# A change to a kernel

A Trainium2 kernel in raw Bass. Each change is traced through the code before it is run; then its result is given, and at the end why.

## The inputs

From the reference program:

~~~python
D_MODEL = 1024
BATCH = 1
SEQ = 256
DEPTH = 4
GRID_W = 64
CTX_LEN = 256
N_MIXERS = 3
N_A = (DEPTH + 2) // 3
N_B = (DEPTH + 1) // 3
N_C = DEPTH // 3
D_FF = 2816
FFN_CONV = 3
A_HEADS = 16
A_KV_HEADS = 4
A_HEAD_DIM = 64
A_WINDOW = 128
A_BLOCK = 128
ROPE_BASE = 10000.0
B_HEADS = 8
B_HEAD_DIM = 128
B_CONV = 3
B_CHUNK = 64
C_HEADS = 4
C_KEY_DIM = 128
C_VAL_DIM = 256
C_GATE_RANK = 16
C_GATE_TAU = 16.0
C_CHUNK = 64
NORM_EPS = 1e-5
DN_ALPHA = (2 * DEPTH) ** 0.25
DN_BETA = (8 * DEPTH) ** -0.25
kernel_name = 'hybrid_interleaved_swa_gdn_gla_prefix_dit'
~~~

The reference program's inputs, by name, type and shape:

~~~text
x: float32 [1, 256, 1024]
c: float32 [1, 1024]
ctx: float32 [1, 256, 1024]
c_ctx: float32 [1024]
ada_w: float32 [4, 1024, 6144]
ada_b: float32 [4, 6144]
ln_g: float32 [4, 2, 1024]
ln_b: float32 [4, 2, 1024]
ffn_w_up: float32 [4, 1024, 5632]
ffn_conv_w: float32 [4, 3, 2816]
ffn_conv_b: float32 [4, 2816]
ffn_w_down: float32 [4, 2816, 1024]
attn_w_qkv: float32 [2, 1024, 1536]
attn_sink: float32 [2, 16]
attn_w_o: float32 [2, 1024, 1024]
gdn_w_in: float32 [1, 1024, 4128]
gdn_conv_w: float32 [1, 3, 3072]
gdn_a_log: float32 [1, 2, 8]
gdn_dt_bias: float32 [1, 2, 8]
gdn_norm_w: float32 [1, 128]
gdn_w_o: float32 [1, 1024, 1024]
gla_w_in: float32 [1, 1024, 3104]
gla_w_gate2: float32 [1, 2, 16, 512]
gla_gate_b: float32 [1, 2, 512]
gla_norm_w: float32 [1, 256]
gla_w_o: float32 [1, 1024, 1024]
~~~

## The kernel

This version passes the check below. Parts that the changes do not touch are left out, as marked.

~~~python
from contextlib import ExitStack, contextmanager
import numpy as np
import concourse.bass as bass
from concourse import mybir
ALU = mybir.AluOpType
ACT = mybir.ActivationFunctionType
AX = mybir.AxisListType
F32 = mybir.dt.float32
F32R = mybir.dt.float32r
U8 = mybir.dt.uint8
P = 128
D = 1024
# ... lines 13 to 15 left out
TOK = CTX + SEQ
TT = TOK // P
# ... lines 18 to 25 left out
PIECE = UNIT // 4
ADA_N = 512
# ... lines 28 to 36 left out
B_HEADS, B_HD = 8, 128
B_TAIL = 4 * B_HEADS
C_HEADS, C_KD, C_VD, C_RANK, C_TAU = 4, 128, 256, 16, 16.0
C_TAIL = 2 * C_RANK
C_K = C_HEADS * C_KD
LEVELS = (1, 2, 4, 8, 16, 32, 64)
NL = len(LEVELS)
# ... lines 44 to 53 left out
ROWS = (96, 96, 128, 128, 128, 112, 75)
STAT = ((4, 5, 6, 4), (0, 1, 2, 7))
K_ID, K_ONE, K_MEAN, K_TRI, K_TRIB, K_STR, K_STRB, K_ROT, K_AM = [P * i for i in range(9)]
# ... lines 57 to 99 left out
class Engine:
    def __init__(self, eng, own, gate):
        self.eng, self.own, self.gate = eng, own, gate
        self.at, self.turn = {}, None
    def skip(self, sem, n=1):
        k = sem.name
        self.at[k] = self.at.get(k, 0) + n
    def next(self, sem, n=1):
        self.skip(sem, n)
        v = self.at[sem.name]
        return v if self.turn is None else v + self.turn[0] * self.turn[1][sem.name]
    def step(self):
        self.skip(self.own)
        return 1
# ... lines 114 to 121 left out
        before = dict(self.at)
# ... lines 123 to 130 left out
def build(nc, a, out):
    with ExitStack() as ctx:
# ... lines 133 to 141 left out
        banks = ctx.enter_context(nc.psum_tensor("bank", [P, 8, 512], F32))
        bank = [banks[:, i, :] for i in range(8)]
        con = sb("con", [P, K_N])
        msk = sb("msk", [P, 2 * NL + 1, P], U8)
# ... lines 146 to 176 left out
        msk_f = sb("msk_f", [P, 2 * NL + 1, P], at=AR0 + (TT * D + ROWT * P) * 4)
# ... lines 178 to 204 left out
        bt = [[sb(f"b{n}{d}", [P, 4, P], at=U0 + (3 + 6 * d + i) * K4) for i, n in enumerate(("D", "E", "AT", "NL", "TT", "A"))]
# ... lines 206 to 211 left out
        zkk = sb("zkk", [P, 32, 32], at=Z0)
        zN = [sb(f"zN{d}", [P, ZF], at=Z0 + (2 + 2 * d) * K4) for d in range(2)]
        ztmp = sb("ztmp", [P, 2, 512], at=Z0 + 6 * K4)
        zT = [sb(f"zT{d}", [P, ZF], at=E0 + 2 * d * K4) for d in range(2)]
# ... lines 216 to 221 stand in the diff
        cvt = sb("cvt", [P, TT, C_HEADS * C_VD], at=AR0 + 8 * K4)
        cla = sb("cla", [P, TT, 2 * C_K], at=AR0 + 16 * K4)
        cAT = sb("cAT", [P, C_HEADS, TOK], at=AR0 + 24 * K4)
        ckl = sb("ckl", [P, C_HEADS, TT, P], at=AR0 + 28 * K4)
        cqe = sb("cqe", [P, C_HEADS, TOK], at=U0)
        cqf = sb("cqf", [P, 2, TOK], at=U0 + 4 * K4)
        ckf = sb("ckf", [P, 2, TOK], at=U0 + 6 * K4)
        co = sb("co", [P, KT, TOK], at=U0 + 8 * K4)
        cg = sb("cg", [P, KT, TOK], at=ADA0)
        cS = sb("cS", [P, C_HEADS, C_VD], at=LN0)
        cF = sb("cF", [P, 2, TOK], at=LN0 + 2 * K4)
        cb = sb("cb", [P, 2, TOK], at=LN0 + 4 * K4)
# ... lines 234 to 237 left out
        cel = sb("cel", [P, C_HEADS, TT], at=LN0 + 6 * K4 + 1536)
# ... lines 239 to 322 left out
        od_ready = sem("outputs_ready")
        s_done = sem("state_product_ready")
        bo_ready = sem("outputs_copied")
        st_upd = sem("states_updated")
# ... lines 327 to 343 left out
        cb_ready = sem("cumulated_copied")
        dx_ready = sem("exponents_ready")
        f_ready = sem("factors_ready")
        qf_ready = sem("factored_queries_ready")
        kf_ready = sem("factored_keys_ready")
        lv_ready = sem("level_product_ready")
        lv_used = sem("level_product_read")
        el_ready = sem("tile_decay_ready")
# ... lines 352 to 354 left out
        own = {e: sem(f"{e}_step") for e in ("sp", "act", "pe", "dve", "pool")}
# ... lines 356 to 372 left out
        KIND = ["attn", "gdn", "gla", "attn"]
# ... lines 374 to 379 left out
        quad = lambda t: t.rearrange("p (a b) -> p a b", a=4)
        ident = con[:, K_ID:K_ID + P]
# ... lines 382 to 388 left out
        def _(eng):
            sp = Engine(eng, own["sp"], gates["sp"])
            unit = [0]
            def load(src, ks=KT, shared=False):
# ... lines 393 to 399 left out
                dst = w_raw[:, s, :].rearrange("p (k n) -> p k n", k=ks)
                eng.dma_start(dst, src).then_inc(w_loaded[s], 16)
                unit[0] += 1
            def load_ada(n):
                if n >= ADA_FIRST + 2:
                    eng.wait_ge(ada_done, sp.next(ada_done))
                src = ada_half(0, n % 2, slice(n // 2 * ADA_N, (n // 2 + 1) * ADA_N))
# ... lines 407 to 425 left out
            for n in range(ADA_FIRST):
                if n >= ADA_SLOTS:
                    eng.wait_ge(ada_done, sp.next(ada_done))
                src = ada_half(0, n % 2, slice(n // 2 * ADA_N, (n // 2 + 1) * ADA_N))
                eng.dma_start(k4(ada_0[:, n % ADA_SLOTS, :]), src).then_inc(ada_0_loaded[n % ADA_SLOTS], 16)
            for l in range(LAYERS):
# ... lines 432 to 472 left out
                S = last(l)
# ... lines 474 to 494 left out
        def _(eng):
            pool = Engine(eng, own["pool"], gates["pool"])
            unit = [0]
            def split(n=1, pieces=4):
                for _ in range(n):
# ... lines 500 to 502 left out
                    for q in range(pieces):
# ... lines 504 to 506 left out
                        src = w_raw[:, s, q * PIECE:(q + 1) * PIECE]
                        eng.tensor_scalar(w_hi[:, q, :], src, 1.0, 0.0, ALU.mult, ALU.add).then_inc(pool.own, pool.step())
                        eng.wait_ge(pool.own, pool.count())
                        pool.stand()
                        eng.tensor_tensor(w_lo[:, q, :], src, w_hi[:, q, :].bitcast(F32), ALU.subtract).then_inc(w_split, 1)
                    pool.skip(w_done, 4 - pieces)
                    unit[0] += 1
            def new_x(l, w):
                for t in range(KT):
                    eng.wait_ge(uhi_ready, pool.next(uhi_ready))
                    T = toks(l)
                    eng.tensor_scalar(x[:, t, T], x[:, t, T], vec[:, LNG(l, w, t):LNG(l, w, t) + 1],
                                      vec[:, LNB(l, w, t):LNB(l, w, t) + 1], ALU.mult, ALU.add).then_inc(x_ready, 1)
            def delta_net():
                tri = (K_TRI, K_TRIB)
                wide = lambda k: con[:, k:k + P].unsqueeze(1).to_broadcast([P, 4, P])
# ... lines 523 to 527 left out
                for s in range(TT):
                    for hg in range(2):
                        if (s, hg) != (0, 0):
                            eng.wait_ge(s_done, pool.next(s_done, 2))
# ... lines 532 to 536 left out
                            eng.wait_ge(hn_ready, 8 + 4 * (hg + 1))
                        for d in range(2):
                            tl = s if d == 0 else s ^ 1
                            E = bt[d][1]
                            eng.wait_ge(e_ready, pool.next(e_ready))
# ... lines 542 to 547 stand in the diff
                        eng.wait_ge(f_ready, pool.next(f_ready))
                        if (d, n) == (0, 0):
# ... lines 550 to 557 stand in the diff
                        if v == 0:
                            ins = eng.tensor_tensor(cqe[:, h, :], cq[:, h, :], F, ALU.mult)
                        elif v == 1:
                            ins = eng.tensor_tensor(ckf[:, n % 2, :], ck[:, h, :], F, ALU.mult)
                        else:
                            b = LEVELS[NL + 1 - v]
                            part = lambda t: t.rearrange("p (n z b) -> p n z b", z=2, b=b)[:, :, 1 - d, :]
                            ins = eng.tensor_tensor(part(cqf[:, n % 2, :]), part(cq[:, h, :]), part(F), ALU.mult)
                        ins.then_inc(qf_ready, 1)
                        if v >= 2:
# ... lines 568 to 574 stand in the diff
                if KIND[l] == "attn":
                    split(5)
                if KIND[l] == "gdn":
                    split(15)
                    delta_net()
# ... lines 580 to 591 left out
        def _(eng):
            act = Engine(eng, own["act"], gates["act"])
            def make_u(l_aff, w, l):
                S = toks(l)
                for t in range(KT):
# ... lines 597 to 606 left out
                    eng.activation(u_hi[:, t, S], u32[:, t % 2, S], ACT.Copy).then_inc(uhi_ready, 1)
            first_u = [0]
            def attention(l):
                slot, T = l // 3, toks(l)
                qts = range(T.start // P, TT)
                for n in range(5):
                    eng.wait_ge(w_done, act.next(w_done, 4))
                    for m in range(2):
                        b = bank[(n % 2) * 2 + m]
                        dst, S = (aq[:, 2 * n + m, T], T) if n < 4 else (ak[:, m, :], slice(0, TOK))
                        eng.activation(dst, b[:, S], ACT.Copy).then_inc(q_copied, 1)
# ... lines 618 to 627 left out
                for i in range(len(pairs) + 4):
# ... lines 629 to 637 left out
                    if 0 <= i - 2 < len(pairs):
# ... lines 639 to 643 left out
                        eng.activation(apt[:, j % 3, :, 0:NK], banks[:, 4:6, 0:NK], ACT.Copy).then_inc(pts_ready, 1)
                    if i >= 5 and i % 2 == 1:
# ... lines 646 to 648 left out
                        eng.activation(u_hi[:, t, q * P:(q + 2) * P], bank[6][:, 0:256], ACT.Copy).then_inc(oh_ready, 1)
                act.skip(pv_done, len(pairs) // 2)
            def tail_hi():
                eng.wait_ge(tail_loaded, act.next(tail_loaded, 16))
                eng.activation(tw_hi[:], tw[:], ACT.Copy).then_inc(tail_h, 1)
            def delta_net():
                tail_hi()
                for p in range(17):
# ... lines 657 to 702 left out
                    if p == 6:
                        eng.wait_ge(kk32_ready, act.next(kk32_ready))
                        for m in range(2):
                            eng.activation(kkc[:, :, 16 * m:16 * m + 16].rearrange("p c t -> p t c"),
                                           bank[4 + m][:].rearrange("p (t c) -> p t c", c=32), ACT.Copy).then_inc(kkc_ready, 1)
                eng.wait_ge(sm_a, 6)
                eng.wait_ge(st_zero, act.next(st_zero))
                for s in range(TT):
                    for hg in range(2):
                        first = (s, hg) == (0, 0)
                        for d in range(2):
# ... lines 714 to 719 left out
                            for g in range(4):
                                R = slice(32 * g, 32 * g + 32)
# ... lines 722 to 726 left out
                        for d in range(2):
                            Dm, E = bt[d][0:2]
                            if not first:
                                eng.wait_ge(s_done, act.next(s_done))
# ... lines 731 to 733 left out
                        for d in range(2):
                            Am = bt[d][5]
                            eng.wait_ge(a_ready, act.next(a_ready))
                            for q in range(2):
                                S, T = slice(64 * q + 32 * d, 64 * q + 32 * d + 32), slice(64 * q + 32 - 32 * d, 64 * q + 64 - 32 * d)
                                ins = eng.activation(Am[T, :, S], quad(bank[3 * d][T, :])[:, :, S], ACT.Copy)
                            ins.then_inc(am_ready, 1)
                        for d in range(2):
                            Am = bt[d][5]
                            S, T = slice(64 * d, 64 * d + 64), slice(64 - 64 * d, 128 - 64 * d)
                            eng.wait_ge(a_ready, act.next(a_ready))
                            eng.activation(Am[T, :, S], quad(bank[3 * d][T, :])[:, :, S], ACT.Copy).then_inc(am_ready, 1)
                eng.wait_ge(ty_ready, act.next(ty_ready, 2))
                eng.wait_ge(s_done, act.next(s_done, 2))
                eng.wait_ge(st_upd, act.next(st_upd))
            def linear_attention():
                eng.wait_ge(tail_loaded, act.next(tail_loaded, 16))
                eng.activation(tw_hi[:], ctw[:], ACT.Copy).then_inc(tail_h, 1)
                for n in range(8):
                    eng.wait_ge(w_done, act.next(w_done, 4))
                    for m in range(2):
                        b = bank[(n % 2) * 2 + m]
                        if n < 2:
                            ins = eng.activation(cq[:, 2 * n + m, :], b[:], ACT.Copy, scale=C_KD ** -0.5)
                        elif n < 4:
                            ins = eng.activation(ck[:, 2 * n - 4 + m, :], b[:], ACT.Copy)
# ... lines 760 to 762 left out
                    if n in (2, 3):
# ... lines 764 to 769 left out
                        for i in range(4):
                            eng.activation(clg[:, i, :], clg[:, i, :], ACT.Exp, scale=-1.0).then_inc(act.own, act.step())
                        eng.wait_ge(act.own, act.count())
                        for i in range(4):
# ... lines 774 to 779 stand in the diff
                        B, F = bank[2 + h % 2][:], cF[:, n % 2, :]
                        if v > 0:
                            eng.wait_ge(dx_ready, act.next(dx_ready))
                        if v == 0:
                            if (d, h) > (0, 0):
                                eng.wait_ge(qf_ready, d * C_HEADS * (NL + 2) + n - 1)
                                eng.wait_ge(kf_ready, d * C_HEADS * NL + h * NL - 1)
                            eng.wait_ge(cum_ready, act.next(cum_ready))
# ... lines 788 to 796 stand in the diff
                        else:
# ... lines 798 to 805 stand in the diff
                    if i >= 4:
                        eng.wait_ge(hs_used, act.next(hs_used))
                    eng.activation(sq[:, i % 4, :], o[:, t, :], ACT.Square).then_inc(hs_ready, 1)
                act.skip(hs_used, 4)
# ... lines 810 to 812 left out
                for t in tiles:
                    eng.wait_ge(og2_ready, act.next(og2_ready))
                    eng.activation(u_hi[:, t, :], o[:, t, :], ACT.Copy).then_inc(oh_ready, 1)
            def load_ada(l, slot, c):
                eng.dma_start(k4(ada_w[:, slot, :]), ada_half(l, slot, bass.ds(c, ADA_N))).then_inc(ada_loaded[slot], 16)
            def norm_stats(l, w):
                S = toks(l)
                strips = slice(S.start // P * 32, P)
                eng.wait_ge(ms_ready, act.next(ms_ready))
                eng.activation(srow[strips, :], bank[STAT[w][0]][strips, 0:P], ACT.Copy).then_inc(mc_ready, 1)
# ... lines 823 to 827 left out
                act.skip(sq_used, 3)
# ... lines 829 to 838 left out
            for l in range(LAYERS):
                T = toks(l)
                if KIND[l] == "attn":
                    attention(l)
                if KIND[l] == "gdn":
                    delta_net()
                    eng.wait_ge(st_upd, act.next(st_upd, 16))
# ... lines 846 to 895 left out
                def g_hi(slot, gf, wait):
# ... lines 897 to 899 left out
                    eng.activation(gs_hi[:, slot, T], gf, ACT.Copy).then_inc(gs_h, 1)
# ... lines 901 to 915 left out
        def _(eng):
# ... lines 917 to 960 left out
            def attention(l):
                slot, T = l // 3, toks(l)
                qts = range(T.start // P, TT)
                def rotate(t, src):
                    if t >= 2:
                        eng.wait_ge(rot_used, pe.next(rot_used))
                    eng.matmul(bank[4 + t % 2][:, 0:SEQ], con[:, K_ROT:K_ROT + P], src, start=True, stop=True).then_inc(rot_ready, 1)
                for n in range(5):
                    column_unit(u_hi, u_lo, (0, 1) if n % 2 == 0 else (2, 3), T if n < 4 else slice(0, TOK),
                                first=u_tile if n == 0 else None)
# ... lines 971 to 1047 left out
            def o_tile(heads):
                def first(k):
# ... lines 1050 to 1052 left out
                return first
            def linear_attention():
                for n in range(8):
                    if n >= 2:
                        eng.wait_ge(q_copied, pe.next(q_copied, 2))
                    column_unit(u_hi, u_lo, (0, 1) if n % 2 == 0 else (2, 3), slice(0, TOK), first=u_tile if n == 0 else None)
# ... lines 1059 to 1063 left out
                    if n in (2, 3):
                        for i in range(4):
                            t, z = divmod(4 * (n - 2) + i, 2)
# ... lines 1067 to 1077 left out
                token_unit((4, 5, 6, 7))
                eng.wait_ge(v_ready, pe.next(v_ready, 4))
                def cumulate(d, h):
                    k = (K_TRI, K_TRIB)[d]
                    for t in range(TT):
# ... lines 1083 to 1134 stand in the diff
                    for n, (w, v) in enumerate(((tw_hi, u_lo), (tw_lo, u_hi), (tw_hi, u_hi))):
                        mm = eng.matmul(bank[7][0:B_TAIL, :], w[:, k, :], v[:, k, :], start=(k == 0 and n == 0), stop=(k == KT - 1 and n == 2))
                mm.then_inc(tail_done, 1)
            def norm_sums():
# ... lines 1139 to 1142 left out
            def norm_rows(first=False):
                if not first:
# ... lines 1145 to 1148 left out
            def values_turned(n):
                for m in range(2):
# ... lines 1151 to 1153 left out
                    for t in range(TT):
                        mm = eng.transpose(bank[6 + m][:, t * P:(t + 1) * P], bo[:, 2 * n + m, t * P:(t + 1) * P], ident)
                    mm.then_inc(tr_ready, 1)
            def delta_net():
                for p in range(16):
                    if 2 <= p < 10 or p >= 14:
                        eng.wait_ge(conv_done, pe.next(conv_done, 2))
                    elif p >= 10:
                        eng.wait_ge(gate_done, pe.next(gate_done, 2))
                    column_unit(u_hi, u_lo, (0, 1) if p % 2 == 0 else (2, 3), slice(0, TOK), first=u_tile if p == 0 else None)
                    if p == 0:
                        tail_rows()
                    if p == 1:
                        eng.wait_ge(tz_ready, pe.next(tz_ready))
                        for t in range(TT):
                            mm = eng.transpose(bank[6][:, t * B_TAIL:(t + 1) * B_TAIL], btz[:, t * P:(t + 1) * P], ident[0:B_TAIL, 0:B_TAIL])
# ... lines 1170 to 1173 left out
                    if 2 <= p <= 5 or p >= 14:
                        norm_rows(first=p in (2, 14))
# ... lines 1176 to 1185 left out
                    if p == 6:
                        eng.wait_ge(hn_ready, pe.next(hn_ready, 2))
                        eng.wait_ge(sm_b, pe.next(sm_b, 2))
                        for th in range(32):
                            tl, h = divmod(th, B_HEADS)
# ... lines 1191 to 1202 left out
                for s in range(TT):
                    for hg in range(2):
                        first = (s, hg) == (0, 0)
# ... lines 1206 to 1210 left out
                        for d in range(2):
                            if not first:
                                eng.wait_ge(st_upd, pe.next(st_upd))
# ... lines 1214 to 1225 left out
                        if first:
                            eng.wait_ge(st_upd, pe.next(st_upd))
                        for d in range(2):
                            if not first:
                                eng.wait_ge(bo_ready, pe.next(bo_ready))
# ... lines 1231 to 1307 left out
            def ada_turn(n, b=6):
                eng.wait_ge(ada_copied, pe.next(ada_copied))
                pe.stand()
                for m in range(4):
                    j = n * 4 + m
                    dst = bank[b][:, j * 2:j * 2 + 2] if isinstance(n, int) else bank[b][:, bass.ds(j * 2, 2)]
# ... lines 1314 to 1344 left out
            for t in range(ROWT):
                R = ROWS[t]
# ... lines 1347 to 1361 left out
            for l in range(LAYERS):
                T = toks(l)
# ... lines 1364 to 1372 left out
                for n in range(3):
# ... lines 1374 to 1376 left out
                    column_unit(u_hi, u_lo, (0, 1) if n % 2 == 0 else (2, 3), T,
                                first=o_tile(B_HEADS if KIND[l] == "gdn" else C_HEADS) if n == 0 and KIND[l] != "attn" else None)
# ... lines 1379 to 1455 left out
        def _(eng):
# ... lines 1457 to 1486 left out
            def u_low(l, t):
                S = toks(l)
# ... lines 1489 to 1503 left out
            def attention(l):
# ... lines 1505 to 1520 left out
                for i in range(len(pairs) + 5):
                    if i >= 6 and i % 2 == 0:
                        e = (i - 6) // 2
                        t, q = pairs[2 * e]
                        S = slice(q * P, (q + 2) * P)
# ... lines 1526 to 1593 left out
            def z_level(d, stage):
                N, U = (t[d][:, 0:1024].rearrange("p (i j) -> p i j", j=32) for t in (zN, zT))
# ... lines 1596 to 1604 left out
            def z_decays():
# ... lines 1606 to 1612 left out
                for d in range(2):
                    N = zN[d][:, 0:1024]
# ... lines 1615 to 1686 left out
            def delta_net():
# ... lines 1688 to 1734 left out
                eng.memset(bS[:], 0.0).then_inc(st_upd, 1)
                dve.skip(w_done, 64)
                for s in range(TT):
                    for hg in range(2):
# ... lines 1739 to 1759 left out
                        for d in range(2):
# ... lines 1761 to 1763 left out
                            eng.tensor_tensor(AT[:], AT[:], quad(bank[3 * d + 2][:]), ALU.mult).then_inc(at_ready, 1)
# ... lines 1765 to 1783 left out
                        for d in range(2):
                            TTm = bt[d][4]
                            i, o = slice(64 * d, 64 * d + 64), slice(64 - 64 * d, 128 - 64 * d)
                            eng.wait_ge(b_ready, dve.next(b_ready))
                            eng.tensor_copy(TTm[i, :, o], quad(bank[3 * d + 2][i, :])[:, :, o]).then_inc(t_ready, 1)
                        for d in range(2):
                            eng.wait_ge(tr_ready, dve.next(tr_ready))
                            eng.tensor_tensor(bt[d][3][:], quad(bank[3 * d + 1][:]), four(b_kd, d), ALU.mult).then_inc(kdm_ready, 1)
                        for d in range(2):
                            eng.wait_ge(ty_ready, dve.next(ty_ready))
                            eng.tensor_tensor(bt[d][5][:], quad(bank[3 * d][:]), four(b_beta, d), ALU.mult).then_inc(vn_ready, 1)
                        for d in range(2):
                            dst = bo[:, hs, tls[d] * P:(tls[d] + 1) * P]
                            eng.wait_ge(od_ready, dve.next(od_ready))
                            if s % 2 == 0:
                                eng.tensor_copy(dst, quad(bank[6 + d][:])).then_inc(bo_ready, 1)
                            else:
                                eng.tensor_tensor(dst, dst, quad(bank[6 + d][:]), ALU.add).then_inc(bo_ready, 1)
                            eng.wait_ge(s_done, dve.next(s_done))
                            for b in range(4):
                                c = col(d, b)
                                ins = eng.scalar_tensor_tensor(bS[:, d, hg * 4 + b, :], bS[:, d, hg * 4 + b, :], b_egl[:, tls[d], c:c + 1],
                                                               bank[3 * d + 2][:, C(b)], ALU.mult, ALU.add)
                            ins.then_inc(st_upd, 1)
                        dve.skip(t_ready, 4)
                eng.wait_ge(bo_ready, dve.next(bo_ready, 16))
                dve.skip(st_upd, 17)
            def linear_attention():
# ... lines 1812 to 1814 left out
                eng.tensor_tensor(tw_lo[:], ctw[:], tw_hi[:].bitcast(F32), ALU.subtract).then_inc(tail_ready, 1)
                eng.wait_ge(tail_done, dve.next(tail_done))
                eng.tensor_copy(clow[0:C_TAIL, :], bank[7][0:C_TAIL, :]).then_inc(low_ready, 1)
                for i in range(8):
                    t, z = divmod(i, 2)
                    eng.wait_ge(l1_ready, dve.next(l1_ready))
                    eng.scalar_tensor_tensor(cla[:, t, z * C_K:(z + 1) * C_K], bank[4 + i % 4][:], 0.0, clg[:, i % 4, :],
                                             ALU.min, ALU.subtract).then_inc(la_ready, 1)
                dve.skip(w_done, 32)
                for n in range(4):
# ... lines 1825 to 1891 stand in the diff
                        eng.wait_ge(hs_ready, dve.next(hs_ready))
                        eng.scalar_tensor_tensor(o[:, t, :], o[:, t, :], vec[:, nw + m:nw + m + 1], gate[:, t, :],
                                                 ALU.mult, ALU.mult).then_inc(og_ready, 1)
                eng.wait_ge(rt_ready, dve.next(rt_ready))
                eng.reciprocal(srow[:], srow[:]).then_inc(hr_ready, 1)
                eng.wait_ge(og_ready, dve.next(og_ready, KT))
                for i in range(len(heads) + 1):
# ... lines 1899 to 1902 left out
                    if i >= 1:
                        for t in heads[i - 1]:
                            eng.wait_ge(oh_ready, dve.next(oh_ready))
                            eng.tensor_tensor(u_lo[:, t, :], o[:, t, :], u_hi[:, t, :].bitcast(F32), ALU.subtract).then_inc(o_ready, 1)
            def fourth(s):
# ... lines 1908 to 1911 left out
                src = w_raw[:, s, 3 * PIECE:]
                eng.tensor_scalar(w_hi[:, 3, :], src, 1.0, 0.0, ALU.mult, ALU.add).then_inc(dve.own, dve.step())
                eng.wait_ge(dve.own, dve.count())
                dve.stand()
                eng.tensor_tensor(w_lo[:, 3, :], src, w_hi[:, 3, :].bitcast(F32), ALU.subtract).then_inc(w_fourth, 1)
            def norm(l, w, final=False):
                S = toks(l)
                mean = bank[STAT[w][2]][:, S]
                strips = slice(S.start // P * 32, P)
                eng.wait_ge(mean_ready, dve.next(mean_ready))
                for t in range(KT):
                    eng.tensor_tensor(x[:, t, S], x[:, t, S], mean, ALU.subtract).then_inc(c_ready, 1)
# ... lines 1924 to 1927 left out
                for t in range(KT + 1):
                    if t < KT:
                        ins = eng.tensor_tensor(x[:, t, S], x[:, t, S], rstd, ALU.mult)
                        ins.then_inc(own["dve"] if final else xh_ready, 1)
                        if final:
                            dve.skip(own["dve"])
# ... lines 1934 to 1937 left out
            eng.tensor_copy(msk[:], msk_f[:]).then_inc(dve.own, dve.step())
# ... lines 1939 to 1956 left out
            for l in range(LAYERS):
                T = toks(l)
# ... lines 1959 to 1983 left out
                U = unit_of_up
# ... lines 1985 to 1991 left out
                with dve.loop(FT // 2, per) as i:
                    if not more:
                        fourth((U + 1) % 2)
                    for m in range(2):
# ... lines 1996 to 1999 left out
                        S = seqs(l)
                        v3 = lambda t, lo, hi: t.rearrange("p (s n) -> p s n", s=2)[:, S[0]:S[-1] + 1, lo:hi]
                        eng.scalar_tensor_tensor(v3(cv[:, m, :], 1, 256), v3(bank[m][:], 0, 255), w0,
                                                          v3(cv[:, m, :], 1, 256), ALU.mult, ALU.add).then_inc(dve.own, dve.step())
                        eng.wait_ge(dve.own, dve.count())
                        dve.stand()
                        eng.scalar_tensor_tensor(v3(cv[:, m, :], 0, 255), v3(bank[m][:], 1, 256), w2,
                                                 v3(cv[:, m, :], 0, 255), ALU.mult, ALU.add).then_inc(conv_done, 1)
# ... lines 2008 to 2051 left out
            S = slice(CTX, TOK)
# ... lines 2053 to 2078 left out
~~~

## The check

Each version is built for the chip and then run in the instruction-level simulator with its race detector on. The run must end, and the outputs must be finite and agree with the reference within bounds. A version can fail by a data race, a semaphore race, a deadlock, NaN or inf, wrong values, a read of memory that it has not written, or a refusal by the build. The simulator fills memory that was never written with NaN and refuses most reads of bytes that still belong to an earlier tile. The race detector takes semaphore waits and drains, with what follows from them, as order. Queue order serves between TensorE's matmuls and transposes, except in the row-tile case below; on another engine it does not order a compute instruction's write after an earlier compute instruction's read, whatever the distance. It also counts as data races, when nothing orders them, two engines on one PSUM bank and 32-partition quadrant, reads included; two matmuls from different row tiles of one tiling mode into one bank and quadrant; and two Pool instructions in which different Q7 cores both read or both write the same 16 partitions, the cores being counted from each operand's start partition. A wait on an engine's compute instruction covers its earlier compute instructions. Most reads of SBUF or PSUM bytes last written under another tensor's name are refused, padding included.

## Change 1, to the kernel above

~~~diff
--- before.py
+++ after.py
@@ -216,6 +216,12 @@
         kkc = sb("kkc", [P, 32, 32], at=E0 + 4 * K4)
         bT32 = [sb("bT320", [P, 32, 32], at=E0 + 4 * K4), sb("bT321", [P, 32, 32], at=E0)]
         bTT32 = [sb("bTT320", [P, 32, 32], at=U0 + K4), sb("bTT321", [P, 32, 32], at=U0 - K4)]
+        C_STAGES = C_HEADS * (NL + 2)
+        SCAN = {}
+        for first, d, hp in ((20, 0, 0), (C_STAGES + 2, 0, 1), (C_STAGES + 20, 1, 0)):
+            for st in range(TT):
+                SCAN[first + 4 * st] = (d, hp, st)
+        state_bank = lambda d, hp, st: 6 + (st % 2 if (d, hp) == (1, 1) else hp)
         PROJ = [4, 5, 6, 7, 8, 9, 10, 11, 12, 13, 14, 15, 0, 1, 2, 3]
         cq = sb("cq", [P, C_HEADS, TOK], at=AR0)
         ck = sb("ck", [P, C_HEADS, TOK], at=AR0 + 4 * K4)
@@ -542,6 +548,7 @@
                             eng.tensor_tensor(E[:], E[:], bq[:, hg * 4:hg * 4 + 4, tl * P:(tl + 1) * P], ALU.mult).then_inc(qd_ready, 1)
                 eng.wait_ge(s_done, pool.next(s_done, 2))
             def linear_attention():
+                pool.skip(od_ready, 16)
                 for d in range(2):
                     for n in range(C_HEADS * (NL + 2)):
                         h, v = divmod(n, NL + 2)
@@ -550,8 +557,8 @@
                             eng.memset(cqf[:], 0.0).then_inc(pool.own, pool.step())
                             eng.memset(ckf[:], 0.0).then_inc(pool.own, pool.step())
                             eng.wait_ge(pool.own, pool.count())
-                        if n == 0 and d == 1:
-                            eng.wait_ge(s_done, pool.next(s_done, 2 * TT))
+                        if d == 1 and n % 18 == 0:
+                            eng.wait_ge(od_ready, pool.next(od_ready, TT))
                         if (d, n) >= (0, 2):
                             eng.wait_ge(lv_ready, pool.next(lv_ready))
                         F = cF[:, n % 2, :]
@@ -568,7 +575,7 @@
                             part = lambda t: t.rearrange("p (n z b) -> p n z b", z=2, b=b)[:, :, d, :]
                             eng.tensor_tensor(part(ckf[:, n % 2, :]), part(ck[:, h, :]), part(F), ALU.mult).then_inc(kf_ready, 1)
                 eng.wait_ge(lv_ready, pool.next(lv_ready, 2))
-                eng.wait_ge(s_done, pool.next(s_done, 2 * TT))
+                eng.wait_ge(od_ready, pool.next(od_ready, 2 * TT))
             split(1)
             pool.skip(uhi_ready, KT)
             for l in range(LAYERS):
@@ -774,6 +781,8 @@
                             eng.activation(clg[:, i, :], clg[:, i, :], ACT.Ln, bias=1.0).then_inc(l1_ready, 1)
                 act.skip(w_done, 16)
                 eng.wait_ge(la_ready, act.next(la_ready, 4))
+                act.skip(od_ready, 16)
+                act.skip(bo_ready, 16)
                 for d in range(2):
                     for n in range(C_HEADS * (NL + 2)):
                         h, v = divmod(n, NL + 2)
@@ -788,9 +797,8 @@
                             eng.activation(cb[:, h % 2, :], B, ACT.Copy).then_inc(cb_ready, 1)
                             eng.activation(F, B, ACT.Exp, scale=1.0 / C_TAU).then_inc(f_ready, 1)
                             end = B.rearrange("p (t n) -> p t n", t=TT)[:, :, (P - 1) * (1 - d)]
-                            if h == 0 and d == 1:
-                                eng.wait_ge(s_done, act.next(s_done, 2 * TT))
-                                eng.wait_ge(st_upd, act.next(st_upd, 2 * TT))
+                            if d == 1 and h % 2 == 0:
+                                eng.wait_ge(st_upd, act.next(st_upd, TT))
                             eng.activation(cel[:, h, :], end, ACT.Exp, scale=1.0 / C_TAU).then_inc(el_ready, 1)
                         elif v == 1:
                             eng.activation(F, F, ACT.Exp, scale=1.0 / C_TAU).then_inc(f_ready, 1)
@@ -798,8 +806,15 @@
                             part = lambda z: F.rearrange("p (n z b) -> p n z b", z=2, b=LEVELS[NL + 1 - v])[:, :, z, :]
                             eng.activation(part(1 - d), part(1 - d), ACT.Exp, scale=1.0 / C_TAU)
                             eng.activation(part(d), part(d), ACT.Exp, scale=-1.0 / C_TAU).then_inc(f_ready, 1)
-                eng.wait_ge(s_done, act.next(s_done, 2 * TT))
-                eng.wait_ge(st_upd, act.next(st_upd, 2 * TT))
+                        step = SCAN.get(d * C_STAGES + n - 3)
+                        if step and step[0] == 0:
+                            _, hp, st = step
+                            tk = slice(st * P, (st + 1) * P)
+                            eng.wait_ge(od_ready, act.next(od_ready))
+                            eng.activation(co[:, 4 * hp:4 * hp + 4, tk], quad(bank[4 + hp][:]), ACT.Copy).then_inc(bo_ready, 1)
+                act.skip(od_ready, 2 * TT)
+                eng.wait_ge(bo_ready, act.next(bo_ready, 4 * TT))
+                act.skip(st_upd, 2 * TT - 2)
             def head_finish(o, heads, dim):
                 tiles = [t for h in heads for t in h]
                 for i, t in enumerate(tiles):
@@ -1083,52 +1098,59 @@
                         mm = eng.matmul(bank[2 + h % 2][:, t * P:(t + 1) * P], cla[:, t, d * C_K + h * C_KD:d * C_K + (h + 1) * C_KD],
                                         con[:, k:k + P], start=True, stop=True)
                     mm.then_inc(cum_ready, 1)
+                def scan_out(d, hp, st):
+                    tl = st if d == 0 else st ^ 1
+                    tk = slice(tl * P, (tl + 1) * P)
+                    if (d, hp, st) != (0, 0, 0):
+                        eng.wait_ge(bo_ready, pe.next(bo_ready))
+                    if st > 0 or (d, hp) in ((0, 1), (1, 0)):
+                        eng.wait_ge(st_upd, pe.next(st_upd))
+                    for j in range(4):
+                        h, z = 2 * hp + j // 2, j % 2
+                        o = bank[4 + hp][:, j * P:(j + 1) * P]
+                        eng.matmul(o, cS[:, h, z * P:(z + 1) * P], cqe[:, h, tk], start=True, stop=False)
+                        mm = eng.matmul(o, cvt[:, tl, h * C_VD + z * P:h * C_VD + (z + 1) * P], cAT[:, h, tk], start=False, stop=True)
+                    mm.then_inc(od_ready, 1)
+                def scan_state(d, hp, st):
+                    tl = st if d == 0 else st ^ 1
+                    for j in range(2):
+                        h = 2 * hp + j
+                        mm = eng.matmul(bank[state_bank(d, hp, st)][:, j * C_VD:(j + 1) * C_VD], ckl[:, h, tl, :], cvt[:, tl, h * C_VD:(h + 1) * C_VD],
+                                        start=True, stop=True)
+                    mm.then_inc(s_done, 1)
                 cumulate(0, 0)
-                for d in range(2):
-                    for n in range(C_HEADS * (NL + 2)):
-                        h, v = divmod(n, NL + 2)
-                        if v == 0 and (d, h) != (1, C_HEADS - 1):
-                            cumulate(*((d, h + 1) if h + 1 < C_HEADS else (1, 0)))
-                        if (d, n) >= (0, 2):
-                            eng.wait_ge(lv_used, pe.next(lv_used))
-                        eng.wait_ge(qf_ready, pe.next(qf_ready))
-                        if v >= 2:
-                            eng.wait_ge(kf_ready, pe.next(kf_ready))
-                        for t in range(TT):
-                            tk = slice(t * P, (t + 1) * P)
-                            dst = bank[n % 2][:, tk]
-                            if v == 0:
-                                mm = eng.matmul(dst, ck[:, h, tk], cq[:, h, tk], start=True, stop=True)
-                            elif v == 1:
-                                mm = eng.transpose(dst, ckf[:, n % 2, tk], ident)
-                            else:
-                                mm = eng.matmul(dst, ckf[:, n % 2, tk], cqf[:, n % 2, tk], start=True, stop=True)
-                        mm.then_inc(lv_ready, 1)
-                    eng.wait_ge(lv_used, pe.next(lv_used, 2))
-                    pe.skip(lv_used, -2)
-                    if d == 0:
+                for N in range(2 * C_STAGES):
+                    d, n = divmod(N, C_STAGES)
+                    h, v = divmod(n, NL + 2)
+                    if v == 0 and (d, h) != (1, C_HEADS - 1):
+                        cumulate(*((d, h + 1) if h + 1 < C_HEADS else (1, 0)))
+                    if N >= 2:
+                        eng.wait_ge(lv_used, pe.next(lv_used))
+                    eng.wait_ge(qf_ready, pe.next(qf_ready))
+                    if v >= 2:
+                        eng.wait_ge(kf_ready, pe.next(kf_ready))
+                    for t in range(TT):
+                        tk = slice(t * P, (t + 1) * P)
+                        dst = bank[n % 2][:, tk]
+                        if v == 0:
+                            mm = eng.matmul(dst, ck[:, h, tk], cq[:, h, tk], start=True, stop=True)
+                        elif v == 1:
+                            mm = eng.transpose(dst, ckf[:, n % 2, tk], ident)
+                        else:
+                            mm = eng.matmul(dst, ckf[:, n % 2, tk], cqf[:, n % 2, tk], start=True, stop=True)
+                    mm.then_inc(lv_ready, 1)
+                    if N == 18:
                         eng.wait_ge(v_ready, pe.next(v_ready, 4))
-                    for s in range(TT):
-                        tl = s if d == 0 else s ^ 1
-                        tk = slice(tl * P, (tl + 1) * P)
-                        for hp in range(2):
-                            if (d, s) != (0, 0):
-                                eng.wait_ge(st_upd, pe.next(st_upd))
-                                eng.wait_ge(bo_ready, pe.next(bo_ready))
-                            for j in range(4):
-                                h, z = 2 * hp + j // 2, j % 2
-                                o = bank[4 + hp][:, j * P:(j + 1) * P]
-                                eng.matmul(o, cS[:, h, z * P:(z + 1) * P], cqe[:, h, tk], start=True, stop=False)
-                                mm = eng.matmul(o, cvt[:, tl, h * C_VD + z * P:h * C_VD + (z + 1) * P], cAT[:, h, tk], start=False, stop=True)
-                            mm.then_inc(od_ready, 1)
-                            for j in range(2):
-                                h = 2 * hp + j
-                                mm = eng.matmul(bank[6 + hp][:, j * C_VD:(j + 1) * C_VD], ckl[:, h, tl, :], cvt[:, tl, h * C_VD:(h + 1) * C_VD],
-                                                start=True, stop=True)
-                            mm.then_inc(s_done, 1)
-                eng.wait_ge(st_upd, pe.next(st_upd, 2))
-                eng.wait_ge(bo_ready, pe.next(bo_ready, 2))
+                    if N in SCAN:
+                        scan_out(*SCAN[N])
+                    if N - 1 in SCAN and SCAN[N - 1][2] < TT - 1:
+                        scan_state(*SCAN[N - 1])
                 eng.wait_ge(lv_used, pe.next(lv_used, 2))
+                for st in range(TT):
+                    if st < TT - 1:
+                        scan_state(1, 1, st)
+                    scan_out(1, 1, st)
+                eng.wait_ge(bo_ready, pe.next(bo_ready))
             def tail_rows():
                 eng.wait_ge(tail_ready, pe.next(tail_ready))
                 for k in range(KT):
@@ -1825,67 +1847,78 @@
                     eng.wait_ge(w_done, dve.next(w_done, 4))
                     for t in range(TT):
                         eng.tensor_copy(cvt[:, t, n * 256:(n + 1) * 256], bank[(n % 2) * 4 + t][:, 0:256]).then_inc(v_ready, 1)
-                stages = C_HEADS * (NL + 2)
-                for d in range(2):
-                    eng.memset(cS[:], 0.0).then_inc(dve.own, dve.step())
-                    for n in range(stages + 2):
-                        if n < stages:
-                            h, v = divmod(n, NL + 2)
-                            B, F = bank[2 + h % 2][:], cF[:, n % 2, :]
-                            R = cb[:, h % 2, :]
-                            if (d, n) >= (0, 2):
-                                eng.wait_ge(qf_ready, dve.next(qf_ready))
-                                if (n - 2) % (NL + 2) >= 2:
-                                    eng.wait_ge(kf_ready, dve.next(kf_ready))
-                            if v == 1:
-                                eng.wait_ge(cb_ready, dve.next(cb_ready))
-                                eng.wait_ge(el_ready, dve.next(el_ready))
-                                q = lambda t: t.rearrange("p (t n) -> p t n", t=TT)
-                                c = (P - 1) * (1 - d)
-                                eng.tensor_tensor(q(F), q(R)[:, :, c:c + 1].to_broadcast([P, TT, P]), q(B), ALU.subtract).then_inc(dx_ready, 1)
-                            elif v >= 2:
-                                b = LEVELS[NL + 1 - v]
-                                pair = lambda t: t.rearrange("p (n m) -> p n m", m=2 * b)
-                                r = b - 1 + d
-                                eng.tensor_tensor(pair(F), pair(B), pair(R)[:, :, r:r + 1].to_broadcast([P, TOK // (2 * b), 2 * b]),
-                                                  ALU.subtract).then_inc(dx_ready, 1)
-                        if n >= 2:
-                            h, v = divmod(n - 2, NL + 2)
-                            src = bank[n % 2][:].rearrange("p (t n) -> p t n", t=TT)
-                            dst = cAT[:, h, :].rearrange("p (t n) -> p t n", t=TT)
-                            eng.wait_ge(lv_ready, dve.next(lv_ready))
-                            if v == 0:
-                                ins = eng.tensor_tensor(dst, src, ident.unsqueeze(1).to_broadcast([P, TT, P]), ALU.mult)
-                            elif v == 1:
-                                ins = eng.tensor_copy(ckl[:, h], src)
-                            else:
-                                lv = NL + 1 - v
-                                eng.wait_ge(lv_used, dve.next(lv_used, 0))
-                                m = msk[:, (NL if d else 0) + lv, :].unsqueeze(1).to_broadcast([P, TT, P])
-                                ins = eng.copy_predicated(dst, m, src)
-                            ins.then_inc(lv_used, 1)
-                            dve.skip(lv_used)
-                    for s in range(TT):
-                        tl = s if d == 0 else s ^ 1
-                        for hp in range(2):
-                            dst = co[:, 4 * hp:4 * hp + 4, tl * P:(tl + 1) * P]
-                            src = bank[4 + hp][:].rearrange("p (a b) -> p a b", a=4)
-                            eng.wait_ge(od_ready, dve.next(od_ready))
-                            if d == 0:
-                                eng.tensor_copy(dst, src).then_inc(bo_ready, 1)
-                            else:
-                                eng.tensor_tensor(dst, dst, src, ALU.add).then_inc(bo_ready, 1)
-                            eng.wait_ge(s_done, dve.next(s_done))
-                            for j in range(2):
-                                h = 2 * hp + j
-                                ins = eng.scalar_tensor_tensor(cS[:, h, :], cS[:, h, :], cel[:, h, tl:tl + 1],
-                                                               bank[6 + hp][:, j * C_VD:(j + 1) * C_VD], ALU.mult, ALU.add)
-                            ins.then_inc(st_upd, 1)
-                    dve.skip(st_upd, 2 * TT)
-                    eng.wait_ge(st_upd, dve.next(st_upd, 0))
+                def scan_update(d, hp, st):
+                    tl = st if d == 0 else st ^ 1
+                    if d == 0:
+                        dve.skip(od_ready)
+                    else:
+                        dst = co[:, 4 * hp:4 * hp + 4, tl * P:(tl + 1) * P]
+                        eng.wait_ge(od_ready, dve.next(od_ready))
+                        if hp == 0:
+                            eng.wait_ge(bo_ready, dve.next(bo_ready, 2 * TT) if st == 0 else dve.next(bo_ready, 0))
+                        eng.tensor_tensor(dst, dst, quad(bank[4 + hp][:]), ALU.add).then_inc(bo_ready, 1)
+                    if st < TT - 1:
+                        eng.wait_ge(s_done, dve.next(s_done))
+                        eng.wait_ge(od_ready, dve.next(od_ready, 0))
+                        for j in range(2):
+                            h = 2 * hp + j
+                            ins = eng.scalar_tensor_tensor(cS[:, h, :], cS[:, h, :], cel[:, h, tl:tl + 1],
+                                                           bank[state_bank(d, hp, st)][:, j * C_VD:(j + 1) * C_VD], ALU.mult, ALU.add)
+                        ins.then_inc(st_upd, 1)
+                        eng.wait_ge(st_upd, dve.next(st_upd))
+                    elif d == 0:
+                        eng.wait_ge(od_ready, dve.next(od_ready, 0))
+                        eng.memset(cS[:, 2 * hp:2 * hp + 2], 0.0).then_inc(st_upd, 1)
+                        dve.skip(st_upd)
+                eng.memset(cS[:], 0.0).then_inc(dve.own, dve.step())
+                for N in range(2 * C_STAGES + 2):
+                    if N < 2 * C_STAGES:
+                        d, n = divmod(N, C_STAGES)
+                        h, v = divmod(n, NL + 2)
+                        B, F = bank[2 + h % 2][:], cF[:, n % 2, :]
+                        R = cb[:, h % 2, :]
+                        if N >= 2:
+                            eng.wait_ge(qf_ready, dve.next(qf_ready))
+                            if (N - 2) % (NL + 2) >= 2:
+                                eng.wait_ge(kf_ready, dve.next(kf_ready))
+                        if v == 1:
+                            eng.wait_ge(cb_ready, dve.next(cb_ready))
+                            eng.wait_ge(el_ready, dve.next(el_ready))
+                            q = lambda t: t.rearrange("p (t n) -> p t n", t=TT)
+                            c = (P - 1) * (1 - d)
+                            eng.tensor_tensor(q(F), q(R)[:, :, c:c + 1].to_broadcast([P, TT, P]), q(B), ALU.subtract).then_inc(dx_ready, 1)
+                        elif v >= 2:
+                            b = LEVELS[NL + 1 - v]
+                            pair = lambda t: t.rearrange("p (n m) -> p n m", m=2 * b)
+                            r = b - 1 + d
+                            eng.tensor_tensor(pair(F), pair(B), pair(R)[:, :, r:r + 1].to_broadcast([P, TOK // (2 * b), 2 * b]),
+                                              ALU.subtract).then_inc(dx_ready, 1)
+                    if N >= 2:
+                        d, n = divmod(N - 2, C_STAGES)
+                        h, v = divmod(n, NL + 2)
+                        src = bank[n % 2][:].rearrange("p (t n) -> p t n", t=TT)
+                        dst = cAT[:, h, :].rearrange("p (t n) -> p t n", t=TT)
+                        eng.wait_ge(lv_ready, dve.next(lv_ready))
+                        if v == 0:
+                            ins = eng.tensor_tensor(dst, src, ident.unsqueeze(1).to_broadcast([P, TT, P]), ALU.mult)
+                        elif v == 1:
+                            ins = eng.tensor_copy(ckl[:, h], src)
+                        else:
+                            lv = NL + 1 - v
+                            eng.wait_ge(lv_used, dve.next(lv_used, 0))
+                            m = msk[:, (NL if d else 0) + lv, :].unsqueeze(1).to_broadcast([P, TT, P])
+                            ins = eng.copy_predicated(dst, m, src)
+                        ins.then_inc(lv_used, 1)
+                        dve.skip(lv_used)
+                    if N - 3 in SCAN:
+                        scan_update(*SCAN[N - 3])
+                for st in range(TT):
+                    if st == 0:
+                        eng.wait_ge(bo_ready, dve.next(bo_ready, TT))
+                    scan_update(1, 1, st)
                 eng.wait_ge(qf_ready, dve.next(qf_ready, 2))
                 eng.wait_ge(kf_ready, dve.next(kf_ready, 2))
-                eng.wait_ge(bo_ready, dve.next(bo_ready, 16))
+                eng.wait_ge(bo_ready, dve.next(bo_ready, TT))
             def head_finish(o, gate, heads, nw):
                 for h in heads:
                     for m, t in enumerate(h):
~~~

### Trace

1. Hunks in order.
 - Names: `C_STAGES`=36; `SCAN` maps 20,24,28,32 to (0,0,st), 38..50 to (0,1,st), 56..68 to (1,0,st). `state_bank` gives bank 6+hp, or 6+st%2 for (1,1).
 - Pool: `s_done` waits become `od_ready` waits, before `cqe` writes at d=1, n=0 and n=18, and at the end.
 - ACT: `cel` guard split by head pair; d=0 outputs copied from banks 4/5 to `co`, raising `bo_ready`; end waits altered.
 - PE: `scan_out`/`scan_state` interleaved with level matmuls; (1,1) scan runs last; `v_ready` wait at N=18; d-boundary waits removed.
 - DVE: one loop over 74 trips; `scan_update` interleaved; `cS` reset per head pair; the last state update is dropped.

2. New names. `SCAN`, `state_bank` and `C_STAGES` are bound in `build` before the engine functions. `quad` is bound at build level too. The keys are distinct. ACT `Copy` from fp32 PSUM [P,4,128] into SBUF `co` is legal, and `co[:, 4*hp+j]` with j=2(h%2)+z gives tile 2h+z, the index the PE layout needs.

3. Are the inputs of `scan_out(0,0,0)` ready at N=20? PE has waited for `lv_used` 19, which covers stages 0..18, hence `cAT` and `ckl` of heads 0,1 (stages 0..17). `qf_ready` 21 covers `cqe`. `v_ready` reached its last four at N=18. The initial `cS` memset precedes those `lv_used` increments on DVE, so the wait covers it. For (0,1) at N=38, `lv_used` 37 covers stages 0..36. For (1,0) at N=56, 55 covers stages 0..54. (1,1) follows the final `pe.next(lv_used, 2)`, which is 72.

4. Count `st_upd` relative to the layer start. DVE raises 1,2,3 for the (0,0) updates, 4 for its memset, 5..7 and 8 for (0,1), 9..11 for (1,0), 12..14 for (1,1). PE waits: (0,0,1..3) take 1..3; (0,1,0..3) take 4..7; (1,0,0..3) take 8..11; (1,1,0) none; (1,1,1..3) take 12..14. Is (1,1,0) missing a wait? Its `cS` heads 2,3 were zeroed at 8, already waited for. ACT takes 4, then 8, then skips 6: 14.

5. Two engines now raise `bo_ready`: can a wait be met by the wrong one? ACT raises 1..8 in order. DVE first raises it in `scan_update(1,0,0)`, after `dve.next(bo_ready, 2 * TT)` = 8. So DVE's 9..16 always follow ACT's eight. Later `next(bo_ready, 0)` still asks for 8; (1,1) starts with 12; the end asks for 16. PE makes 15 single waits plus one. ACT skips 16 for the earlier layer, then waits for 16 more. That agrees with eight gdn steps times two.

6. `od_ready` and `s_done`. PE raises `od_ready` 16 times; DVE skips one per d=0 call, then waits at `next(od_ready, 0)`, so call (0,0,0) waits for 1 and (0,0,3) for 4. ACT waits for 1..8 and skips 8. Pool takes 4, 8, 16. `s_done` is raised 12 times and DVE waits 12 times, only for st<3.

7. Is a `cS` write ordered after PE's read? `eng.wait_ge(od_ready, dve.next(od_ready, 0))` stands before both the update and the memset. Own read-after-write: each update ends in `wait_ge(st_upd, dve.next(st_upd))`; a memset is followed by `skip`, and the next update of the other pair waits for a higher value (5 after memset 4, 9 after memset 8) before the zeroed heads are read. The first memset is covered by DVE's own `lv_used` waits.

8. Deadlock, first trip: PE N=24 wants `bo_ready` 1 and `st_upd` 1. ACT copies after stage 23 (23-3=20), having issued `f_ready` for it; DVE updates at N=23 after its `dx_ready` and level read. It needs `s_done` 1, issued by PE at N=21, which needs `lv_used` 20 from DVE N=21. No cycle. Middle: Pool stage 36 wants `od_ready` 4 from PE N=32, which needs ACT stage 31 and DVE N=31. ACT stage 36 wants `st_upd` 4, made at DVE N=35; DVE asks for that `el_ready` only at N=37. Pool 54 wants 8 from PE N=50; ACT 54 wants `st_upd` 8 from DVE N=53. PE N=56 needs `bo_ready` 8 from ACT 53. All point backward.

9. Last trips: PE issues state(1,1,0), then out(1,1,0) after `bo_ready` 12 (DVE N=71). DVE adds, raises 13, takes `s_done` 10, raises 12 on `st_upd`. PE's state(1,1,1) did not wait for it; out(1,1,1) takes both. Progress continues to 16.

10. PSUM banks 6 and 7. State(1,1,0) writes bank 6 after `scan_out(1,0,3)` waited for `st_upd` 11, the last DVE read of it. State(1,1,1) writes bank 7, last read for (0,1,2), long waited. State(1,1,2) rewrites bank 6 after out(1,1,1) waited for 12, the read of state(1,1,0). For other pairs, `scan_out(st)` waits for update st-1 before `scan_state(st)` reuses the bank. Banks 4 and 5 are held by `bo_ready`.

11. What did the removed boundary waits guard? Stage 36 writes bank 0 after `lv_used` 35, which covers stage 34. `cumulate(1,1)` at N=36 writes bank 3, last read by DVE for stage 35; PE waited for `kf_ready` of stage 35, downstream of that read. `cF` parity survives since 36 is even; ACT's `qf_ready` and `kf_ready` waits at v=0 still cover stage 34.

12. d=1 overwrites of d=0 inputs. `cAT[0]` (stage 36) and `ckl[0]` (stage 37) are written after `lv_ready` 37 and 38, later in PE order than the N=32 scan. `cAT[2]` (stage 54) follows `lv_ready` 55, past N=50. MATMULs complete in program order by the Trainium skill's TensorE page. `cqe` heads 0,1 wait for `od_ready` 4, heads 2,3 for 8. `cel` is guarded by 4 and 8.

13. `co` is now written by ACT from stage 23, earlier than before. Its bytes, U0+8*K4 up, could hold projection inputs; `od_ready` 1 lies behind every projection matmul on PE. DVE reads ACT's values in (1,0,0) only after 8. After the scan ACT reads `co` behind 16. The last DVE reads of `cS` and `cel` precede `scan_out(1,1,3)` through `st_upd` 14, so Pool's end wait covers them.

14. DVE totals: `qf_ready` 70 single waits plus 2 = 72; `kf_ready` 54 plus 2 = 56, matching Pool. Totals of `st_upd` and `s_done` shrink to 14 and 12; SP's lines and part of the others are left out, so whether any of them counts these cannot be seen. Skipping the st=3 update is harmless, since each direction restarts from zero.

15. Weighing: no fault is found in the printed lines. The riskiest new access is DVE's in-place add on `co` written by ACT, with the shared `bo_ready`; `dve.next(bo_ready, 2 * TT)` closes both. The remaining risk is an unseen wait on a shortened total, which would hang. The forecast is that the version passes.

Verdict before the run: it passes the check (chance of passing: 85 in 100).

### Result

The version passed the check. It also gave the right result on a Trainium2 chip.

## Why change 1 passed

A near version failed with a data race:

~~~text
PsumBankConflict: PSUM bank conflict (core 0): DVE READ(bank) and the earlier PE WRITE(bank) both use PSUM bank 7, partitions 0-31, and nothing orders them: the earlier instruction is PE instruction #8596 and engine DVE is only synchronized with PE instructions through #8594.
Prior Instruction I-12436 :  PE Matmult out=[dt.float32@bank_set+3840:[[4096, 128], [1, 256]]] in=[dt.float32@cvt_141_set+768:[[4096, 128], [1, 256]], dt.float32@ckl_144_set+1536:[[2048, 128], [1, 128]]] start_tensor_calc=True stop_tensor_calc=True tile_size=(128, 128) tile_position=(0, 0)  update:S[state_product_ready]++1
[cut]
~~~

From that version to this one:

~~~diff
--- before.py
+++ after.py
@@ -222,4 +222,5 @@
             for st in range(TT):
                 SCAN[first + 4 * st] = (d, hp, st)
+        state_bank = lambda d, hp, st: 6 + (st % 2 if (d, hp) == (1, 1) else hp)
         PROJ = [4, 5, 6, 7, 8, 9, 10, 11, 12, 13, 14, 15, 0, 1, 2, 3]
         cq = sb("cq", [P, C_HEADS, TOK], at=AR0)
@@ -1115,5 +1116,5 @@
                     for j in range(2):
                         h = 2 * hp + j
-                        mm = eng.matmul(bank[6 + hp][:, j * C_VD:(j + 1) * C_VD], ckl[:, h, tl, :], cvt[:, tl, h * C_VD:(h + 1) * C_VD],
+                        mm = eng.matmul(bank[state_bank(d, hp, st)][:, j * C_VD:(j + 1) * C_VD], ckl[:, h, tl, :], cvt[:, tl, h * C_VD:(h + 1) * C_VD],
                                         start=True, stop=True)
                     mm.then_inc(s_done, 1)
@@ -1863,5 +1864,5 @@
                             h = 2 * hp + j
                             ins = eng.scalar_tensor_tensor(cS[:, h, :], cS[:, h, :], cel[:, h, tl:tl + 1],
-                                                           bank[6 + hp][:, j * C_VD:(j + 1) * C_VD], ALU.mult, ALU.add)
+                                                           bank[state_bank(d, hp, st)][:, j * C_VD:(j + 1) * C_VD], ALU.mult, ALU.add)
                         ins.then_inc(st_upd, 1)
                         eng.wait_ge(st_upd, dve.next(st_upd))
~~~

The tail after the last level is the tightest place. PE issues `scan_state(1, 1, 0)`, `scan_out(1, 1, 0)`, then `scan_state(1, 1, 1)`. Only `scan_out(1, 1, 1)` waits for `st_upd` 12, which marks DVE's read of the first product. The second product is therefore written while DVE may still read the first.

`state_bank` puts these products in banks 6, 7, 6. The third is safe because `scan_out(1, 1, 1)` has waited for `st_upd` 12 before it.

The near version used `bank[6 + hp]`, bank 7 every time. Its message names a PE write at `bank_set+3840` = 7·512+256, so j = 1. The operands `cvt_141_set+768` and `ckl_144_set+1536` give h = 3 and tl = 0, and with `st ^ 1` that is st = 1. The DVE read is likely the update for st = 0. DVE reached only #8594, likely the last matmul of `scan_out(1, 1, 0)` behind `od_ready` 13, while the write is #8596.

The deciding rule, that two engines on one bank and quadrant need an order, comes from the check and the message. The Trainium skill's PSUM page describes the same hazard on the chip. The near version on a chip: not run.

The trace in hindsight. The forecast was right. Step 10 decided it: banks 6, 7, 6, with `st_upd` 12 before bank 6 is reused. Step 9 had already noted that "PE's state(1,1,1) did not wait for it", which is exactly the gap the near version fell into. The closing step named the shared `bo_ready` and the add on `co` as the riskiest access; the near run points to the bank reuse instead, which step 10 had closed. Steps 13 and 14 rested partly on left-out lines: what else uses the bytes of `co`, and whether an unseen wait counts the shortened `st_upd` (14) and `s_done` (12). The pass settles the feared hang for this check and for the chip run, and shows no reported conflict over `co`.

To carry over. When a kernel is reordered so that PE issues the next product before it waits for the reader of the last one, check that consecutive products use different PSUM banks, and that the wait for the first reader stands before its bank is written again.
